# A change to a kernel

A Trainium2 kernel in raw Bass for eight cores. Each change is traced through the code before it is run; then its result is given, and at the end why.

## The inputs

From the reference program:

~~~python
D_MODEL = 1024
BATCH = 1
SEQ = 1024
DEPTH = 1
D_MIX = D_MODEL
CONV_WIDTH = D_MIX // 2
CONV_K = 3
ATTN_HEADS = 8
HEAD_DIM = 64
ATTN_WIDTH = ATTN_HEADS * HEAD_DIM
IDX_HEADS = 8
IDX_DIM = 64
TOPK_MAX = 256
Q_BLOCK = 128
GROUP_DIM = 64
N_GROUPS = D_MIX // GROUP_DIM
NORM_EPS = 1e-6
NEG_INF = -1e30
IN_SPLIT_SIZES = (CONV_WIDTH, CONV_WIDTH, CONV_WIDTH, CONV_WIDTH,
                  ATTN_WIDTH, ATTN_WIDTH, ATTN_WIDTH, ATTN_WIDTH,
                  IDX_HEADS * IDX_DIM, IDX_DIM, IDX_HEADS)
IN_COLS = sum(IN_SPLIT_SIZES)
kernel_name = "hybrid_shortconv_dsa_alibi_adaln"
_drawn_inputs = setup_inputs
def setup_inputs(seed: int = 0) -> dict:
    key = jax.random.key(seed)
    ks = jax.random.split(key, 12)
    f32 = jnp.float32
    x = jax.random.normal(ks[0], (BATCH, SEQ, D_MODEL), f32)
    c = jax.random.normal(ks[1], (BATCH, D_MODEL), f32)
    w_ada = jax.random.normal(ks[2], (DEPTH, D_MODEL, 3 * D_MODEL), f32) * (0.5 * D_MODEL ** -0.5)
    b_ada = jax.random.normal(ks[3], (DEPTH, 3 * D_MODEL), f32) * 0.02
    w_in = jax.random.normal(ks[4], (DEPTH, D_MODEL, IN_COLS), f32) * (D_MODEL ** -0.5)
    conv_w = jax.random.normal(ks[5], (DEPTH, CONV_K, CONV_WIDTH), f32) * (CONV_K ** -0.5)
    conv_b = jax.random.normal(ks[6], (DEPTH, CONV_WIDTH), f32) * 0.02
    idx_k_gain = 1.0 + 0.02 * jax.random.normal(ks[7], (DEPTH, IDX_DIM), f32)
    idx_k_bias = 0.02 * jax.random.normal(ks[8], (DEPTH, IDX_DIM), f32)
    mix_norm_gain = 1.0 + 0.02 * jax.random.normal(ks[9], (DEPTH, D_MIX), f32)
    w_out = jax.random.normal(ks[10], (DEPTH, D_MIX, D_MODEL), f32) * (D_MIX ** -0.5)
    final_gain = 1.0 + 0.02 * jax.random.normal(ks[11], (D_MODEL,), f32)
    return {"x": x, "c": c, "w_ada": w_ada, "b_ada": b_ada, "w_in": w_in,
            "conv_w": conv_w, "conv_b": conv_b, "idx_k_gain": idx_k_gain,
            "idx_k_bias": idx_k_bias, "mix_norm_gain": mix_norm_gain,
            "w_out": w_out, "final_gain": final_gain}
def setup_inputs(seed=0):
    import zlib
    import numpy as np
    out = dict(_drawn_inputs(seed))
    spreads = {}
    factors = {'conv_b': 8.0,
     'idx_k_gain': 4.777,
     'idx_k_bias': 5.523,
     'mix_norm_gain': 8.0,
     'final_gain': 2.824}
    for name, (base, spread) in spreads.items():
        noise = np.random.default_rng([zlib.crc32(name.encode()), seed]).standard_normal(out[name].shape)
        drawn = base * np.exp(spread * noise) if base else spread * noise
        out[name] = __import__('jax').numpy.asarray(drawn.astype(out[name].dtype))
    for name, factor in factors.items():
        out[name] = (out[name] * factor).astype(out[name].dtype)
    return out
~~~

## The kernel

This version passes the check below. Parts that the changes do not touch are left out, as marked.

~~~python
from contextlib import ExitStack
import concourse.bass as bass
from concourse import mybir
CORES = 8
P = 128
S = 1024
DM = 1024
KT = DM // P
NT = S // P
HALF = 512
HD = 64
HEADS = 8
PAIRS = HEADS // 2
GROUPS = HALF // HD
CT = HALF // P
# ... lines 16 to 24 left out
CW = P + HALO
COL = {"cb": 0, "cc": 512, "cx": 1024, "cz": 1536, "q": 2048, "k": 2560, "v": 3072, "az": 3584, "qi": 4096}
COL_KI = 4608
KIW = HD + HEADS
V_C, V_SCALE, V_SHIFT, V_CW, V_CB, V_GAIN, V_KG, V_KB, V_OWN, V_END = 0, 8, 16, 24, 36, 40, 48, 49, 50, 52
# ... lines 30 to 34 left out
ACT = mybir.ActivationFunctionType
# ... lines 36 to 47 stand in the diff
    with ExitStack() as ctx:
# ... lines 49 to 52 left out
        def sem(name):
            return ctx.enter_context(nc.semaphore(name))
        def region(*spec):
# ... lines 56 to 63 stand in the diff
        k_raw, k_sq, z_k, ki_s, qi2, qi_raw, _, over_first = region(
            ("k_raw", [P, S], F32), ("k_sq", [P, NT, HD], F32), ("z_k", [P, NT, HD], F32), ("ki_s", [P, S], F32R),
            ("qi2", [P, PAIRS, 2, 2, P], F32R), ("qi_raw", [P, S], F32), ("before_over", [P, S], F32),
# ... lines 67 to 75 left out
        _, wki_cat, wki_raw, wi_cat, centre, centre_gain = region(
            ("before_wki", [P, 6 * S], F32), ("wki_cat", [P, KT, P], F32R), ("wki_raw", [P, KT, KIW], F32),
            ("wi_cat", [P, KT, 2 * HEADS], F32R), ("centre", [P, 2, HD], F32), ("centre_gain", [P, P], F32))
        _, k2_raw, k2_hi = region(("before_k2", [P, 4 * S], F32), ("k2_raw", [P, SLAB], F32), ("k2_hi", [P, SLAB], F32R))
        _, k2_lo = region(("before_k2_lo", [P, 4 * S], F32), ("k2_lo", [P, SLAB], F32R))
        k_s = sb("k_s", [P, HEADS, S], F32R)
        (ring_raw,) = region(("ring_raw", [P, SLOTS, SLAB], F32))
        ring_lo = sb("ring_lo", [P, SLOTS, SLAB], F32R)
        ring_hi = sb("ring_hi", [P, SLOTS, SLAB], F32R)
        (h_raw,) = region(("h_raw", [P, KT, 2, CW], F32))
        h_own = sb("h_own", [P, KT, 2, CW], F32R)
# ... lines 87 to 90 left out
        (silu_row,) = region(("silu_row", [P, S], F32))
        z_gate = sb("z_gate", [P, 2, HALF], F32)
        ident = sb("ident", [P, P], F32)
        ones = sb("ones", [P, 1], F32)
        vec = sb("vec", [P, V_END], F32)
# ... lines 96 to 99 left out
        silu_c = sb("silu_c", [P, 3, KT], F32)
        half_gain = sb("half_gain", [P, KT], F32)
# ... lines 102 to 127 left out
        y_sq, y_c, o_raw, tap_out = row(late_a, 0), row(late_a, 4), row(late_a, 5), late_a[:, 3, HALF:HALF + P]
        b_v2, b_v = row(late_a, 3), late_a[:, 5, HALF:S]
        conv_in = late_b[:, 0:2, 0:4 * CW].rearrange("p t (a c n) -> p t a c n", a=2, c=2)
        final_gain, x_own, gate_part, gate_all = (rows2(late_b, r) for r in (0, 2, 4, 6))
        result, scaled, fin_sq = rows2(late_a, 0), rows2(late_a, 2), rows2(late_a, 4)
        ps_l = ps("ps_l", [P, 2, S])
        ps_p = ps("ps_p", [P, 2, HALF])
        ps_m = ps("ps_m", [P, 2, HALF])
        vec_in = sem("vec_in")
        x_loaded = [sem(f"x_loaded{i}") for i in range(KT)]
        ki_in = sem("ki_in")
# ... lines 139 to 142 left out
        late_in = sem("late_in")
        stored = [sem("stored0"), sem("stored1")]
        const_step = sem("const_step")
# ... lines 146 to 150 left out
        silu_spread = sem("silu_spread")
# ... lines 152 to 157 left out
        mod_made = sem("mod_made")
# ... lines 159 to 163 left out
        w_low = sem("w_low")
        w_used = sem("w_used")
# ... lines 166 to 169 left out
        centre_scaled = sem("centre_scaled")
        centre_turned = sem("centre_turned")
        centre_done = sem("centre_done")
# ... lines 173 to 176 left out
        ki_z = sem("ki_z")
        ki_turned = sem("ki_turned")
# ... lines 179 to 183 left out
        k_low = sem("k_low")
        qi_copied = sem("qi_copied")
# ... lines 186 to 200 left out
        gate_added = sem("gate_added")
# ... lines 202 to 209 left out
        u_made = sem("u_made")
# ... lines 211 to 216 left out
        selected = sem("selected")
# ... lines 218 to 225 left out
        var_done = sem("var_done")
# ... lines 227 to 234 stand in the diff
        fin_base = sem("fin_base")
# ... lines 236 to 238 left out
        silu_saved = sem("silu_saved")
        own_scaled = sem("own_scaled")
# ... lines 241 to 247 stand in the diff
        own_low = sem("own_low")
# ... lines 249 to 260 left out
        def loaded(name):
            if name in APART:
                return apart_in[APART.index(name)], 16
            i = PLACE[name]
            return w_loaded[i % SLOTS], 16 * (i // SLOTS + 1)
        def part(ring, name, **shape):
            form = "p (k n) -> p k n" if shape else None
            if name == "k2":
# ... lines 269 to 278 stand in the diff
        def in_halves(t):
            return t.rearrange("p (h n) -> p h n", h=2)
# ... lines 281 to 290 left out
        def cols(half):
            return slice(half * HALF, (half + 1) * HALF)
        def bank_of_v(t):
            return ps_m[:, t, :] if t < 2 else ps_l[:, (t - 2) % 4 // 2, cols(t % 2)]
        def doubled(t):
            return t.rearrange("p (g c n) -> p g c n", c=2, n=HD)
# ... lines 297 to 300 left out
        def groups(t):
            return t.rearrange("p (g n) -> p g n", n=HD)
# ... lines 303 to 306 left out
        def _(sp):
            sp.dma_start(vec[:], vecs).then_inc(vec_in, 16)
            def load_x(kt):
                sp.dma_start(x_in[:, kt, :], xt[:, kt, :]).then_inc(x_loaded[kt], 16)
            def load(name):
                i = PLACE[name]
                if i >= SLOTS:
                    before = STREAM[i - SLOTS]
                    if before in SPLIT:
                        sp.wait_ge(w_used, USED[before] + 1)
                    else:
                        sp.wait_ge(gate_added, int(before[1:]) + 1)
                sp.dma_start(ring_raw[:, i % SLOTS, :], stream[i]).then_inc(w_loaded[i % SLOTS], 16)
            def load_ada(a, kt):
# ... lines 321 to 341 stand in the diff
                sp.dma_start(wv_raw[:, 2 * i:2 * i + 2, :], w_v[:, 2 * i:2 * i + 2, :]).then_inc(v_in[i], 16)
            for name in STREAM[PLACE["k3"] + 1:]:
# ... lines 344 to 360 stand in the diff
            for h in range(2):
                sp.wait_ge(stored[h], 16)
        @block.gpsimd
        def _(pool):
            G = nc.gpsimd
# ... lines 366 to 383 left out
            def slab_low(name):
                pool.wait_ge(w_high, SPLIT[name] + 1)
                G.tensor_tensor(part(ring_lo, name), part(ring_raw, name), part(ring_hi, name).bitcast(F32),
                                ALU.subtract).then_inc(w_low, 1)
# ... lines 388 to 401 left out
            link(G.tensor_scalar(score[:], score[:], own[:, 0:1], NEG, ALU.is_lt, ALU.mult))
            G.affine_select(out=score[:, OWN:S], in_=score[:, OWN:S], compare_op=ALU.is_ge, fill=NEG, base=0,
                            pattern=[[-1, P]], channel_multiplier=1).then_inc(const_done, 1)
# ... lines 405 to 410 stand in the diff
                two = slice(2 * i, 2 * i + 2)
                G.tensor_tensor(wv_lo[:, two, :], wv_raw[:, two, :], wv_hi[:, two, :].bitcast(F32),
                                ALU.subtract).then_inc(wv_low, 1)
# ... lines 414 to 417 left out
            pool.wait_ge(v_mm, NT // 2)
            G.memset(gate_part, 0.0).then_inc(gate_cleared, 1)
            G.iota(neg_dist, pattern=[[HALF, 2], [1, HALF]], base=-OWN, channel_multiplier=-1,
                   allow_small_or_imprecise_dtypes=True).then_inc(dist_made, 1)
# ... lines 422 to 428 stand in the diff
                G.tensor_tensor(gate_part, gate_part, part(ring_raw, f"g{k}", k=2, n=HALF), ALU.add).then_inc(gate_added, 1)
# ... lines 430 to 460 left out
            slab_low("cc3")
            slab_low("cx3")
            conv_taps(1)
# ... lines 464 to 471 stand in the diff
            act.wait_ge(vec_in, 16)
            A.activation(silu_c[:, 0, :], vec[:, V_C:V_C + KT], ACT.Tanh, scale=0.5).then_inc(silu_tanh, 1)
            def square(kt):
                act.wait_ge(x_loaded[kt], 16)
                if kt >= 4:
                    act.wait_ge(x_summed, kt - 3)
                A.activation(sq[:, sq_slot(kt), :], x_in[:, kt, :], ACT.Square).then_inc(x_sq, 1)
            def scaled_high(kt):
                act.wait_ge(mod_made, kt + 1)
                A.activation(h_hi[:, kt, :], x_in[:, kt, :], ACT.Copy, scale=mod[:, 0, kt:kt + 1]).then_inc(h_high, 1)
            def slab_high(name):
                act.wait_ge(*loaded(name))
# ... lines 484 to 506 stand in the diff
            A.activation(root[:, 0, :], ps_m[:, 0, 0:NT], ACT.Sqrt, scale=1.0 / DM, bias=eps[:, 0:1]).then_inc(r_root, 1)
            act.wait_ge(r_spread, 1)
            A.activation(in_halves(r_all[:]), ps_m[:], ACT.Copy).then_inc(r_copied, 1)
# ... lines 510 to 513 left out
            def own_shifted(kt):
                if kt == 0:
                    act.wait_ge(own_scaled, 1)
                act.wait_ge(mod_made, KT + kt + 1)
                A.activation(h_raw[:, kt, 0, :], h_raw[:, kt, 0, :], ACT.Identity, scale=mod[:, 0, kt:kt + 1],
                             bias=mod[:, 1, kt:kt + 1]).then_inc(own_made, 1)
            def turned_high(dst, src, turned, done):
                for half in range(2):
                    act.wait_ge(turned, half + 1)
                    A.activation(dst[:, 2 * half:2 * half + 2, :, 0, :], two_pairs(src, half), ACT.Copy).then_inc(done, 1)
            def values_weight_high(i):
                act.wait_ge(v_in[i], 16)
# ... lines 526 to 549 stand in the diff
            act.wait_ge(ki_var, 1)
            A.activation(root_k[:, 0, :], kvar[:], ACT.Sqrt, scale=1.0 / HD, bias=eps[:, 0:1]).then_inc(ki_root, 1)
# ... lines 552 to 565 stand in the diff
                act.wait_ge(scored, i + 1)
                A.activation(bank_of_score(i), bank_of_score(i), ACT.Relu).then_inc(relu_done, 1)
# ... lines 568 to 576 left out
            def value_high(t):
                act.wait_ge(v_mm, t + 1)
                if t == 0:
                    act.wait_ge(rel_added, HEADS)
                A.activation(v_s[:, t, :, 0:HD], groups(bank_of_v(t)), ACT.Copy, scale=root[:, 1, t:t + 1]).then_inc(v_high, 1)
# ... lines 582 to 584 left out
            def gate_slab(k):
                act.wait_ge(*loaded(f"g{k}"))
                A.activation(part(ring_raw, f"g{k}"), part(ring_raw, f"g{k}"), ACT.Copy,
                             scale=silu_c[:, 2, k:k + 1]).then_inc(gate_scaled, 1)
# ... lines 589 to 604 left out
            slab_high("q1")
            slab_high("q2")
            act.wait_ge(w_used, USED["cb3"] + 1)
# ... lines 608 to 617 stand in the diff
            act.wait_ge(bv_summed, 1)
            A.activation(b_v2[0:2, :], ps_p[0:2, 0, :], ACT.Copy).then_inc(bv_taken, 1)
            slab_high("cx1")
# ... lines 621 to 640 left out
            def turned_p_high(h):
                for half in range(2):
                    act.wait_ge(p_turned, 2 * h + half + 1)
# ... lines 644 to 654 stand in the diff
                    last = A.activation(rs[:, 0, 1, h:h + 1], var[:, 1, h:h + 1], ACT.Sqrt, scale=1.0 / HD,
                                        bias=tiny[:, h:h + 1])
                last.then_inc(rs_root, 1)
            def conv_started(t):
                act.wait_ge(u_made, t + 1)
                A.activation(conv_t[:, t * P:(t + 1) * P], u[:, t * CW + 2:t * CW + 2 + P], ACT.Identity,
                             scale=vec[:, V_CW + 2 * CT + t:V_CW + 2 * CT + t + 1],
                             bias=vec[:, V_CB + t:V_CB + t + 1]).then_inc(conv_first, 1)
            for h in range(HEADS):
# ... lines 664 to 666 left out
                if h == 0:
                    slab_high("cc3")
                    slab_high("cx3")
                if h < 2:
# ... lines 671 to 698 stand in the diff
            act.wait_ge(fin_base, 1)
            act.wait_ge(fin_squared, 2)
            A.activation(fin[:, 3:4], fin[:, 1:2], ACT.Sqrt, scale=1.0 / DM, bias=fin[:, 2:3]).then_inc(fin_root, 1)
        @block.vector
        def _(dve):
# ... lines 704 to 715 left out
            def modulate(a, kt, silu):
                dve.wait_ge(ada_in[kt], 16 * (a + 1))
                V.tensor_tensor_reduce(ada[:, kt, :], ada[:, kt, :], silu, 1.0,
                                       vec[:, (V_SCALE, V_SHIFT)[a] + kt:(V_SCALE, V_SHIFT)[a] + kt + 1],
                                       ALU.mult, ALU.add, mod[:, a, kt:kt + 1]).then_inc(mod_made, 1)
            def sum_square(kt):
                dve.wait_ge(x_sq, kt + 1)
                if kt > 1:
                    dve.wait_ge(x_summed, kt - 1)
                V.tensor_tensor(sq[:, 0, :], sq[:, 0, :], sq[:, sq_slot(kt), :], ALU.add).then_inc(x_summed, 1)
            def scaled_low(kt):
                dve.wait_ge(h_high, kt + 1)
# ... lines 728 to 748 stand in the diff
            def keys_low(c):
# ... lines 750 to 753 left out
            def turned_low(dst, src, high, done):
                for half in range(2):
                    dve.wait_ge(high, half + 1)
                    two = slice(2 * half, 2 * half + 2)
                    V.tensor_tensor(dst[:, two, :, 1, :], two_pairs(src, half), dst[:, two, :, 0, :].bitcast(F32),
# ... lines 759 to 788 stand in the diff
            dve.wait_ge(ki_root, 1)
            link(V.reciprocal(root_k[:, 1, :], root_k[:, 0, :]))
            V.tensor_tensor(z_k[:], ki_parts(1), root_k[:, 1, :].unsqueeze(2).to_broadcast([P, NT, HD]),
                            ALU.mult).then_inc(ki_z, 1)
# ... lines 793 to 822 left out
            def queries_scaled():
                dve.wait_ge(w_used, USED["q3"] + 1)
                for half in range(2):
                    four = slice(4 * half, 4 * half + 4)
                    V.tensor_tensor(doubled(q_raw[:, half, :]),
# ... lines 828 to 838 stand in the diff
                link(V.tensor_scalar(junk[:], score[:], cand[:, 0:1].bitcast(F32), 0.0, ALU.is_ge, ALU.add,
# ... lines 840 to 889 left out
            def sum_out(pr):
# ... lines 891 to 903 left out
                for h in (2 * pr, 2 * pr + 1):
                    at = slice(h * HD, (h + 1) * HD)
# ... lines 906 to 908 left out
            def normalise(pr):
                dve.wait_ge(rs_root, pr + 2)
                two = slice(2 * pr, 2 * pr + 2)
                link(V.reciprocal(rs[:, 1, 1, two], rs[:, 0, 1, two]))
                for h in (2 * pr, 2 * pr + 1):
# ... lines 914 to 939 stand in the diff
                    dve.wait_ge(gate_spread, 1)
                    V.tensor_scalar(gate_all, ps_p[:], 1.0, None, ALU.mult).then_inc(gate_copied, 1)
# ... lines 942 to 945 left out
                    conv_norm()
# ... lines 947 to 958 stand in the diff
                dve.wait_ge(out_mm, h + 1)
                link(V.tensor_tensor(result[:, h, :], ps_p[:, h, :], gate_all[:, h, :], ALU.mult))
                V.tensor_tensor(result[:, h, :], result[:, h, :], x_own[:, h, :], ALU.add).then_inc(out_added, 1)
# ... lines 962 to 972 left out
        def _(pe):
            T = nc.tensor
            pe.wait_ge(const_step, 2)
            pe.wait_ge(silu_done, 1)
            for t in range(KT):
# ... lines 978 to 989 stand in the diff
                pe.wait_ge(h_low, kt + 1)
                for half in range(2):
                    dst = ps_l[:, 0, cols(half)]
# ... lines 993 to 996 left out
            def first_keys(c, kt):
                if kt == 0:
                    pe.wait_ge(w_low, SPLIT[f"k{c}"] + 1)
                    if c == 1:
                        pe.wait_ge(centre_done, 1)
                for half in range(2):
# ... lines 1003 to 1027 stand in the diff
                    last.then_inc(x_mm, 1)
            def keys_half(c, half, first=0, last=KT):
                for kt in range(first, last):
                    ins = keys(c, kt, half)
                if half == 1 and last == KT:
                    ins.then_inc(w_used, 1)
            def project_slab(group, i, dst):
                name = f"{group}{i}"
                pe.wait_ge(w_low, SPLIT[name] + 1)
                hi, lo = (part(r, name, k=2, n=HALF) for r in (ring_hi, ring_lo))
                for j in range(2):
                    kt = 2 * i + j
                    T.matmul(dst, own_tok(kt, 1), hi[:, j, :], start=(kt == 0), stop=False)
                    T.matmul(dst, own_tok(kt, 1), lo[:, j, :], start=False, stop=False)
                    last = T.matmul(dst, own_tok(kt, 0), hi[:, j, :], start=False, stop=(kt == KT - 1))
                last.then_inc(w_used, 1)
# ... lines 1044 to 1046 left out
            def turn(dst, src, n=4):
                for t in range(n):
                    last = T.transpose(dst[:, t * P:(t + 1) * P], src[:, t * P:(t + 1) * P], ident[:])
                return last
            def turn_heads(bank, src, half, done):
# ... lines 1052 to 1082 stand in the diff
                dst = ps_p[:, 1, 0:2 * HEADS]
# ... lines 1084 to 1095 stand in the diff
                    pe.wait_ge(k_low, 6)
                elif t == 2:
                    pe.wait_ge(rel_added, HEADS)
# ... lines 1099 to 1103 left out
                for i in range(3 * KT):
                    kt, (h, w) = i // 3, ((h_hi, wv_hi), (h_hi, wv_lo), (h_lo, wv_hi))[i % 3]
                    ins = T.matmul(dst, h[:, kt, tok], w[:, kt, :], start=(i == 0), stop=(i == 3 * KT - 1))
# ... lines 1107 to 1186 left out
            def weigh(h):
# ... lines 1188 to 1194 left out
                for kt in range(NT):
                    if kt % 4 == 0:
                        pe.wait_ge(pt_low, 2 * h + kt // 4 + 1)
                    for half in range(2):
                        last = T.matmul(dst, pt[:, h % 2, half, kt * P:(kt + 1) * P], v_s[:, kt, h, :],
# ... lines 1200 to 1217 stand in the diff
                    logits(h + 2)
# ... lines 1219 to 1230 left out
                if h == 4:
                    pe.wait_ge(gate_copied, 1)
                    pe.wait_ge(conv_tap, 2 * CT)
# ... lines 1234 to 1240 stand in the diff
            project_out(0)
            project_out(1)
            pe.wait_ge(y_made, 1 + 6)
# ... lines 1244 to 1252 stand in the diff
                project_out(KT - 1, [half])
def kernel(x, c, w_ada, b_ada, w_in, conv_w, conv_b, idx_k_gain, idx_k_bias, mix_norm_gain, w_out, final_gain):
# ... lines 1255 to 1261 left out
    x2, w, wa, wo = np.asarray(x)[0], tiles(np.asarray(w_in)[0]), tiles(np.asarray(w_ada)[0]), np.asarray(w_out)[0]
# ... lines 1263 to 1281 left out
    both = np.stack([wa_t[DM:2 * DM].reshape(KT, P, DM), wa_t[0:DM].reshape(KT, P, DM)])
# ... lines 1283 to 1293 left out
    for core in range(CORES):
# ... lines 1295 to 1299 left out
    ins = {n: nc.dram_tensor(n, a.shape, F32, kind="ExternalInput").ap() for n, a in maps[0].items()}
# ... lines 1301 to 1305 left out
~~~

## The check

Each version is built for the chip and then run in the instruction-level simulator with its race detector on. The run must end, and the outputs must be finite and agree with the reference within bounds. A version can fail by a data race, a semaphore race, a deadlock, NaN or inf, wrong values, a read of memory that it has not written, or a refusal by the build. The simulator fills memory that was never written with NaN and refuses most reads of bytes that still belong to an earlier tile.

## Change 1, to the kernel above

~~~diff
--- before.py
+++ after.py
@@ -36,12 +36,11 @@
 SLAB = 1024
 SLOTS = 5
 STREAM = (["k0", "k1"] + [f"qi{i}" for i in range(4)] + ["k3"]
-          + [f"{n}{i}" for n in ("az", "cz", "cb", "q", "g") for i in range(4)]
-          + [n for t in range(CT) for n in (f"cc{t}", f"cx{t}")]
-          + [f"g{i}" for i in range(4, KT)] + [f"wo{i}" for i in (0, 1, 2, 3, 4, 7)])
-APART = ["wo5", "wo6"]
+          + [f"{n}{i}" for n in ("az", "cz", "cb", "q") for i in range(4)] + [f"g{i}" for i in range(KT)]
+          + [n for t in range(CT) for n in (f"cc{t}", f"cx{t}")] + [f"wo{i}" for i in range(3)])
+APART = [f"wo{i}" for i in range(3, KT)]
 PLACE = {n: i for i, n in enumerate(STREAM + APART)}
-SPLIT = {n: i for i, n in enumerate([n for n in STREAM if n[0] not in "gw"] + [f"wo{i}" for i in range(KT)])}
+SPLIT = {n: i for i, n in enumerate(n for n in STREAM if n[0] not in "gw")}
 USED = {n: i for i, n in enumerate(["k0", "k1"] + [f"qi{i}" for i in range(4)] + ["k2"] + list(SPLIT)[6:])}
 TAKEN = {1: 0, 0: 1, 2: 2, 3: 3}
 def build(nc, xt, xo, vecs, w_ki, w_ada, w_v, w_k2, stream, gate_bias, fgain_in, out):
@@ -56,8 +55,7 @@
             with ExitStack() as st:
                 return [sb(name, shape, dt, st) for name, shape, dt in spec]
         late_b, late_a = region(("late_b", [P, KT, S], F32), ("late_a", [P, KT, S], F32))
-        _, yt_hi, yt_lo = region(("before_yt", [P, (2 * KT - 2) * S], F32), ("yt_hi", [P, KT, P], F32R),
-                                 ("yt_lo", [P, KT, P], F32R))
+        _, yt = region(("before_yt", [P, (2 * KT - 2) * S], F32), ("yt", [P, KT, P], F32))
         h_both = sb("h_both", [P, 2, KT, S], F32R)
         h_lo, h_hi = h_both[:, 0], h_both[:, 1]
         (x_in,) = region(("x_in", [P, KT, S], F32))
@@ -227,8 +225,7 @@
         rs_root = sem("rs_root")
         y_made = sem("y_made")
         y_turned = sem("y_turned")
-        y_high = sem("y_high")
-        y_low = sem("y_low")
+        y_ready = sem("y_ready")
         out_mm = sem("out_mm")
         out_added = sem("out_added")
         fin_squared = sem("fin_squared")
@@ -241,7 +238,7 @@
         k2_high = sem("k2_high")
         silu_moved = sem("silu_moved")
         k2_low = sem("k2_low")
-        apart_in = [sem("apart_in0"), sem("apart_in1")]
+        apart_in = [sem(f"apart_in{i}") for i in range(len(APART))]
         u_clear = sem("u_clear")
         own_made = sem("own_made")
         own_high = sem("own_high")
@@ -269,10 +266,9 @@
                 slab = (k2_raw if ring is ring_raw else k2_hi if ring is ring_hi else k2_lo)[:]
             elif name in APART:
                 at = APART.index(name)
-                if ring is ring_hi:
-                    return (h_lo[:, 4:6, HALF:S], h_hi[:, 0:2, HALF:S])[at]
-                r = (2, 6)[at]
-                return (late_b if ring is ring_raw else h_lo)[:, r:r + 2, HALF:S]
+                if at == 4:
+                    return late_a[:, KT - 1, :].rearrange("p (k n) -> p k n", k=2)
+                return (late_b[:, 2:4, HALF:S], late_b[:, 4:6, HALF:S], late_b[:, 6:8, HALF:S], late_a[:, 0:2, HALF:S])[at]
             else:
                 slab = ring[:, PLACE[name] % SLOTS, :]
             return slab.rearrange(form, **shape) if form else slab
@@ -321,21 +317,37 @@
                 if a == 1:
                     sp.wait_ge(mod_made, kt + 1)
                 sp.dma_start(ada[:, kt, :], w_ada[a, kt]).then_inc(ada_in[kt], 16)
+            sp.dma_start(wki_raw[:].rearrange("p k n -> p (k n)"), w_ki).then_inc(ki_in, 16)
+            load_ada(0, 0)
             load_x(0)
-            load_ada(0, 0)
-            sp.dma_start(wki_raw[:].rearrange("p k n -> p (k n)"), w_ki).then_inc(ki_in, 16)
             load("k0")
+            load_ada(0, 1)
             load_x(1)
-            load_ada(0, 1)
             load("k1")
-            for kt in range(2, KT):
-                load_x(kt)
-                load_ada(0, kt)
+            load_ada(0, 2)
+            load_x(2)
+            load_ada(0, 3)
+            load_x(3)
+            load_ada(0, 4)
+            load_ada(0, 5)
+            load_x(4)
+            load_ada(0, 6)
+            load_x(5)
+            load_ada(0, 7)
+            load_x(6)
+            load_x(7)
             sp.dma_start(k2_raw[:], w_k2).then_inc(k2_in, 16)
-            for kt in range(KT):
+            for kt in range(3):
                 load_ada(1, kt)
-            for i in range(4):
-                load(f"qi{i}")
+            load("qi0")
+            load_ada(1, 3)
+            load("qi1")
+            load_ada(1, 4)
+            load_ada(1, 5)
+            load("qi2")
+            load_ada(1, 6)
+            load_ada(1, 7)
+            load("qi3")
             load("k3")
             for i in range(4):
                 sp.wait_ge(mod_made, KT + i + 1)
@@ -344,17 +356,17 @@
                 if name == "g0":
                     sp.wait_ge(gate_cleared, 1)
                     sp.dma_start(gate_part[0:1], gate_bias.rearrange("(a h n) -> a h n", a=1, h=2)).then_inc(bias_in, 16)
-                if name == "cx2":
+                if name == "wo0":
                     sp.wait_ge(v_mm, NT)
+                    sp.wait_ge(selected, 1)
                     for at, apart in enumerate(APART):
                         sp.dma_start(part(ring_raw, apart), stream[PLACE[apart]].rearrange("p (k n) -> p k n", k=2)
                                      ).then_inc(apart_in[at], 16)
-                if name == "wo7":
-                    sp.wait_ge(u_made, CT)
-                    sp.dma_start(x_own, xo.rearrange("p (h n) -> p h n", h=2)).then_inc(late_in, 16)
-                    sp.dma_start(final_gain, fgain_in.rearrange("(a h n) -> a h n", a=1, h=2).to_broadcast([P, 2, HALF])
-                                 ).then_inc(late_in, 16)
                 load(name)
+            sp.wait_ge(u_made, CT)
+            sp.dma_start(x_own, xo.rearrange("p (h n) -> p h n", h=2)).then_inc(late_in, 16)
+            sp.dma_start(final_gain, fgain_in.rearrange("(a h n) -> a h n", a=1, h=2).to_broadcast([P, 2, HALF])
+                         ).then_inc(late_in, 16)
             for h in range(2):
                 sp.wait_ge(out_done, h + 1)
                 sp.dma_start(out[:, h * HALF:(h + 1) * HALF], scaled[:, h, :]).then_inc(stored[h], 16)
@@ -405,6 +417,8 @@
             pool.wait_ge(mod_made, KT + 4)
             for i in range(4):
                 slab_low(f"qi{i}")
+            pool.wait_ge(k2_high, 1)
+            G.tensor_tensor(k2_lo[:], k2_raw[:], k2_hi[:].bitcast(F32), ALU.subtract).then_inc(k2_low, 1)
             slab_low("k3")
             for i in range(4):
                 pool.wait_ge(wv_high, i + 1)
@@ -422,7 +436,7 @@
             for i in range(4):
                 slab_low(f"q{i}")
             pool.wait_ge(bias_in, 16)
-            for k in range(KT // 2):
+            for k in range(KT):
                 pool.wait_ge(gate_scaled, k + 1)
                 if k > 0:
                     pool.wait_ge(gate_added, k)
@@ -464,8 +478,6 @@
             for t in range(2, CT):
                 conv_product(t)
                 conv_taps(t)
-            for i in range(KT):
-                slab_low(f"wo{i}")
         @block.scalar
         def _(act):
             A = nc.scalar
@@ -484,23 +496,25 @@
                 A.activation(part(ring_hi, name), part(ring_raw, name), ACT.Copy).then_inc(w_high, 1)
             act.wait_ge(const_step, 1)
             A.activation(tiny[:, 0:1], eps[:], ACT.Sqrt)
-            square(0)
-            act.wait_ge(silu_spread, 1)
-            A.activation(in_halves(silu_row[:]), ps_m[:], ACT.Copy).then_inc(silu_saved, 1)
-            scaled_high(0)
             act.wait_ge(ki_in, 16)
             A.activation(wki_cat[:, :, 0:HD], wki_raw[:, :, 0:HD], ACT.Copy).then_inc(ki_w_high, 1)
             A.activation(wi_cat[:, :, 0:HEADS], wki_raw[:, :, HD:KIW], ACT.Copy).then_inc(ki_w_high, 1)
+            act.wait_ge(silu_spread, 1)
+            A.activation(in_halves(silu_row[:]), ps_m[:], ACT.Copy).then_inc(silu_saved, 1)
+            act.wait_ge(x_loaded[0], 16)
+            scaled_high(0)
             slab_high("k0")
+            square(0)
             square(1)
             scaled_high(1)
             slab_high("k1")
-            for kt in range(2, KT):
+            for kt in range(2, KT - 2):
                 square(kt)
-                if kt < 6:
-                    scaled_high(kt)
-            scaled_high(6)
-            scaled_high(7)
+                scaled_high(kt)
+            square(KT - 2)
+            square(KT - 1)
+            scaled_high(KT - 2)
+            scaled_high(KT - 1)
             act.wait_ge(k2_in, 16)
             A.activation(k2_hi[:], k2_raw[:], ACT.Copy).then_inc(k2_high, 1)
             act.wait_ge(x_mm, 1)
@@ -526,24 +540,27 @@
                 act.wait_ge(mod_made, KT + 4 + i + 1)
                 two = slice(2 * i, 2 * i + 2)
                 A.activation(wv_hi[:, two, :], wv_raw[:, two, :], ACT.Copy).then_inc(wv_high, 1)
-            for kt in range(3):
+            def own_halves_high(a):
+                act.wait_ge(own_made, 4 * a + 4)
+                four = slice(4 * a, 4 * a + 4)
+                A.activation(h_own[:, four, 1, :], h_raw[:, four, 0, :], ACT.Copy).then_inc(own_high, 1)
+            for kt in range(4):
                 own_shifted(kt)
             act.wait_ge(k_raw_made, 1)
             A.activation(ps_l[:, 0, :], silu_row[:], ACT.Copy).then_inc(silu_moved, 1)
-            own_shifted(3)
             slab_high("qi0")
+            own_halves_high(0)
             keys_high(1)
             slab_high("qi1")
             own_shifted(4)
             own_shifted(5)
+            slab_high("qi2")
             own_shifted(6)
             own_shifted(7)
-            act.wait_ge(own_made, KT)
-            A.activation(h_own[:, :, 1, :], h_raw[:, :, 0, :], ACT.Copy).then_inc(own_high, 1)
+            own_halves_high(1)
             A.activation(shift2[:, :, 0], mod[:, 1, :], ACT.Copy).then_inc(shift_high, 1)
             act.wait_ge(ki_bias, 1)
             A.activation(k_raw[0:HD, :], k_raw[0:HD, :], ACT.Identity, bias=b_ki[0:HD, 0:1]).then_inc(ki_copied, 1)
-            slab_high("qi2")
             act.wait_ge(ki_tok, 1)
             A.activation(k_sq[:], ki_parts(0), ACT.Square).then_inc(ki_sq, 1)
             slab_high("qi3")
@@ -552,14 +569,14 @@
             keys_high(0)
             slab_high("k3")
             values_weight_high(0)
+            act.wait_ge(w_used, USED["qi3"] + 1)
+            A.activation(doubled(qi_raw[:]), groups(ps_p[:, 0, :]).unsqueeze(2).to_broadcast([P, HEADS, 2, HD]),
+                         ACT.Copy).then_inc(qi_copied, 1)
             values_weight_high(1)
             act.wait_ge(ki_turned, 1)
             for half in range(2):
                 A.activation(ki_s[0:HD, cols(half)], ps_l[0:HD, 0, cols(half)], ACT.Identity,
                              bias=vec[0:HD, V_KB:V_KB + 1]).then_inc(ki_high, 1)
-            act.wait_ge(w_used, USED["qi3"] + 1)
-            A.activation(doubled(qi_raw[:]), groups(ps_p[:, 0, :]).unsqueeze(2).to_broadcast([P, HEADS, 2, HD]),
-                         ACT.Copy).then_inc(qi_copied, 1)
             values_weight_high(2)
             turned_high(qi2, ps_p, qi_turned, qi_high)
             for i in range(HEADS):
@@ -608,10 +625,12 @@
             A.activation(c_b[:], ps_p[:, 0, :], ACT.Copy).then_inc(cb_copied, 1)
             slab_high("q3")
             value_high(4)
-            for k in range(KT // 2):
+            for k in range(KT - 3):
+                gate_slab(k)
+            value_high(5)
+            for k in range(KT - 3, KT):
                 gate_slab(k)
             slab_high("cc0")
-            value_high(5)
             slab_high("cx0")
             slab_high("cc1")
             value_high(6)
@@ -644,11 +663,11 @@
                     if h >= 2:
                         act.wait_ge(pv_done, h - 1)
                     A.activation(pt[:, h % 2, 0, cols(half)], ps_l[:, 1, cols(half)], ACT.Copy).then_inc(pt_high, 1)
-            def mixed_high(n, first, last, bank):
+            def mixed(n, first, last, bank):
                 act.wait_ge(y_turned, n + 1)
                 for kt in range(first, last):
-                    A.activation(yt_hi[:, kt, :], bank[:, (kt - first) * P:(kt - first + 1) * P], ACT.Copy,
-                                 scale=half_gain[:, kt:kt + 1]).then_inc(y_high, 1)
+                    A.activation(yt[:, kt, :], bank[:, (kt - first) * P:(kt - first + 1) * P], ACT.Copy,
+                                 scale=half_gain[:, kt:kt + 1]).then_inc(y_ready, 1)
             def attention_root(pr):
                 act.wait_ge(var_done, 2 * (pr + 1) + (1 if pr >= 2 else 0))
                 for h in (2 * pr, 2 * pr + 1):
@@ -671,28 +690,17 @@
                     conv_copy(h + 2)
                 if h < CT:
                     conv_started(h)
-                if h == 3:
-                    slab_high("wo0")
-                    slab_high("wo1")
-                if h == 4:
-                    slab_high("wo2")
-                    slab_high("wo3")
-                if h == 5:
-                    slab_high("wo4")
-                    slab_high("wo5")
                 if h == 6:
                     act.wait_ge(var_done, 1 + 4)
                     A.activation(rs[:, 0, 0, :], var[:, 0, :], ACT.Sqrt, scale=1.0 / HD, bias=eps[:, 0:1]).then_inc(rs_root, 1)
                     attention_root(0)
                     attention_root(1)
-                    slab_high("wo6")
             attention_root(2)
-            mixed_high(0, 0, CT, ps_p[:, 0, :])
-            mixed_high(1, CT, CT + 2, ps_l[:, 1, 0:HALF])
-            slab_high("wo7")
+            mixed(0, 0, CT, ps_l[:, 0, 0:HALF])
+            mixed(1, CT, CT + 2, ps_l[:, 1, 0:HALF])
             attention_root(3)
-            mixed_high(2, CT + 2, CT + 3, ps_l[:, 1, HALF:])
-            mixed_high(3, CT + 3, KT, ps_m[:, 0, :])
+            mixed(2, CT + 2, CT + 3, ps_l[:, 1, HALF:])
+            mixed(3, CT + 3, KT, ps_m[:, 0, :])
             for h in range(2):
                 act.wait_ge(out_added, h + 1)
                 A.activation(fin_sq[:, h, :], result[:, h, :], ACT.Square, accum_out=fin[:, h:h + 1]).then_inc(fin_squared, 1)
@@ -728,21 +736,29 @@
                 V.scalar_tensor_tensor(h_lo[:, kt, :], x_in[:, kt, :], mod[:, 0, kt:kt + 1], h_hi[:, kt, :].bitcast(F32),
                                        ALU.mult, ALU.subtract).then_inc(h_low, 1)
             silu_bank = ps_m[:].rearrange("p a n -> p (a n)")
+            dve.wait_ge(const_step, 7)
+            V.tensor_scalar(centre_gain[:], centre_gain[:], vec[:, V_KG:V_KG + 1], None, ALU.mult).then_inc(centre_scaled, 1)
             dve.wait_ge(silu_saved, 1)
             modulate(0, 0, silu_bank)
             scaled_low(0)
-            dve.wait_ge(const_step, 7)
-            V.tensor_scalar(centre_gain[:], centre_gain[:], vec[:, V_KG:V_KG + 1], None, ALU.mult).then_inc(centre_scaled, 1)
-            for kt in range(1, KT):
-                modulate(0, kt, silu_bank if kt < 6 else silu_row[:])
-                if kt < KT - 1:
-                    sum_square(kt)
+            dve.wait_ge(centre_turned, 1)
+            V.tensor_scalar(centre[:, 1, :], ps_p[:, 1, 0:HD], 1.0, None, ALU.mult).then_inc(centre_done, 1)
+            for kt in range(1, 4):
+                modulate(0, kt, silu_bank)
                 scaled_low(kt)
-                if kt == 3:
-                    dve.wait_ge(centre_turned, 1)
-                    V.tensor_scalar(centre[:, 1, :], ps_p[:, 1, 0:HD], 1.0, None, ALU.mult).then_inc(centre_done, 1)
-                if kt == KT - 2:
-                    sum_square(KT - 1)
+                sum_square(kt)
+            modulate(0, 4, silu_bank)
+            modulate(0, 5, silu_bank)
+            scaled_low(4)
+            sum_square(4)
+            modulate(0, 6, silu_bank)
+            scaled_low(5)
+            sum_square(5)
+            modulate(0, 7, silu_bank)
+            sum_square(6)
+            scaled_low(6)
+            sum_square(7)
+            scaled_low(7)
             def keys_scaled(c):
                 dve.wait_ge(w_used, USED[f"k{c}"] + 1)
                 V.tensor_tensor(bank_of_k(c), bank_of_k(c), in_halves(r_all[:]), ALU.mult).then_inc(k_scaled, 1)
@@ -759,30 +775,34 @@
                                     ALU.subtract).then_inc(done, 1)
             def shift(kt, silu=silu_row[:]):
                 modulate(1, kt, silu)
+            def own_halves_low(a):
+                dve.wait_ge(own_high, a + 1)
+                four = slice(4 * a, 4 * a + 4)
+                V.tensor_tensor(h_own[:, four, 0, :], h_raw[:, four, 0, :], h_own[:, four, 1, :].bitcast(F32),
+                                ALU.subtract).then_inc(own_low, 1)
             shift(0)
-            shift(1)
             dve.wait_ge(r_root, 1)
             V.reciprocal(root[:, 1, :], root[:, 0, :]).then_inc(r_inverse, 1)
-            dve.wait_ge(k2_high, 1)
-            V.tensor_tensor(k2_lo[:], k2_raw[:], k2_hi[:].bitcast(F32), ALU.subtract).then_inc(k2_low, 1)
+            shift(1)
             shift(2)
+            shift(3)
             dve.wait_ge(r_copied, 1)
             V.tensor_tensor(h_raw[:, :, 0, :], x_in[:, :, OWN - HALO:S],
                             r_all[:, OWN - HALO:S].unsqueeze(1).to_broadcast([P, KT, CW]), ALU.mult).then_inc(own_scaled, 1)
             dve.wait_ge(ki_mm, 1)
             dve.wait_ge(own_scaled, 1)
             V.tensor_tensor(k_raw[:], ps_l[:, 0, :], r_all[:], ALU.mult).then_inc(k_raw_made, 1)
-            shift(3)
             keys_scaled(1)
             dve.wait_ge(silu_moved, 1)
-            for kt in range(4, KT):
-                shift(kt, ps_l[:, 0, :])
+            shift(4, ps_l[:, 0, :])
+            shift(5, ps_l[:, 0, :])
             keys_low(1)
+            own_halves_low(0)
+            shift(6, ps_l[:, 0, :])
+            shift(7, ps_l[:, 0, :])
             dve.wait_ge(ki_bias_mm, 1)
             V.tensor_scalar(b_ki[0:HD, :], ps_l[0:HD, 0, 0:1], 1.0, None, ALU.mult).then_inc(ki_bias, 1)
-            dve.wait_ge(own_high, 1)
-            V.tensor_tensor(h_own[:, :, 0, :], h_raw[:, :, 0, :], h_own[:, :, 1, :].bitcast(F32),
-                            ALU.subtract).then_inc(own_low, 1)
+            own_halves_low(1)
             keys_scaled(0)
             dve.wait_ge(ki_sq, 1)
             V.tensor_reduce(kvar[:], k_sq[:], axis=mybir.AxisListType.X, op=ALU.add).then_inc(ki_var, 1)
@@ -828,11 +848,6 @@
                                     groups(ps_p[:, 1, :])[:, four, :].unsqueeze(2).to_broadcast([P, 4, 2, HD]),
                                     head_scale[:, four].unsqueeze(2).unsqueeze(3).to_broadcast([P, 4, 2, HD]),
                                     ALU.mult).then_inc(q_scaled, 1)
-            def gate_sum(k):
-                dve.wait_ge(*loaded(f"g{k}"))
-                dve.wait_ge(gate_added, k)
-                V.scalar_tensor_tensor(gate_part, part(ring_raw, f"g{k}", k=2, n=HALF), silu_c[:, 2, k:k + 1], gate_part,
-                                       ALU.mult, ALU.add).then_inc(gate_added, 1)
             link(V.memset(cand[:], 0))
             def bisect(i):
                 junk = over_first if i <= 2 else over
@@ -914,26 +929,14 @@
                     at = slice(h * HD, (h + 1) * HD)
                     V.scalar_tensor_tensor(y_a[:, at], o_raw[:, at], rs[:, 1, 1, h:h + 1], z_gate[:, 0, at], ALU.mult,
                                            ALU.mult).then_inc(y_made, 1)
-            def mixed_low(first, last, bank):
-                dve.wait_ge(y_high, last)
-                for kt in range(first, last):
-                    V.scalar_tensor_tensor(yt_lo[:, kt, :], bank[:, (kt - first) * P:(kt - first + 1) * P],
-                                           half_gain[:, kt:kt + 1], yt_hi[:, kt, :].bitcast(F32), ALU.mult,
-                                           ALU.subtract).then_inc(y_low, 1)
             value_low(7)
             turned_low(q2, ps_m, q_high, q_low)
             mask(0)
             mask(1)
-            gate_sum(4)
             for h in range(HEADS):
                 turned_p_low(h)
                 if h + 2 < HEADS:
                     mask(h + 2)
-                if h == 0:
-                    gate_sum(5)
-                if h == 1:
-                    gate_sum(6)
-                    gate_sum(7)
                 if h in (2, 4):
                     sum_out(h // 2 - 1)
                 if h == 3:
@@ -947,12 +950,8 @@
             normalise(0)
             normalise(1)
             normalise(2)
-            mixed_low(0, CT, ps_p[:, 0, :])
             sum_out(3)
-            mixed_low(CT, CT + 2, ps_l[:, 1, 0:HALF])
-            mixed_low(CT + 2, CT + 3, ps_l[:, 1, HALF:])
             normalise(3)
-            mixed_low(CT + 3, KT, ps_m[:, 0, :])
             dve.wait_ge(late_in, 32)
             dve.wait_ge(gate_copied, 1)
             for h in range(2):
@@ -978,12 +977,15 @@
                 last = T.matmul(ps_m[:, t // 4, t % 4 * P:(t % 4 + 1) * P], silu_c[:, 2, t:t + 1].to_broadcast([P, P]),
                                 ident[:], start=True, stop=True)
             last.then_inc(silu_spread, 1)
-            def keys(c, kt, half):
+            def keys(c, kt, half, parts=(0, 1)):
                 hi, lo = (part(r, f"k{c}", k=KT, n=P)[:, kt, :] for r in (ring_hi, ring_lo))
                 dst = bank_of_k(c)[:, half, :]
-                T.matmul(dst, hi, h_hi[:, kt, cols(half)], start=(kt == 0), stop=False)
-                T.matmul(dst, hi, h_lo[:, kt, cols(half)], start=False, stop=False)
-                return T.matmul(dst, lo, h_hi[:, kt, cols(half)], start=False, stop=(kt == KT - 1))
+                if 0 in parts:
+                    T.matmul(dst, hi, h_hi[:, kt, cols(half)], start=(kt == 0), stop=False)
+                    ins = T.matmul(dst, hi, h_lo[:, kt, cols(half)], start=False, stop=False)
+                if 1 in parts:
+                    ins = T.matmul(dst, lo, h_hi[:, kt, cols(half)], start=False, stop=(kt == KT - 1))
+                return ins
             def index_key(kt):
                 if kt == 0:
                     pe.wait_ge(ki_w_low, 1)
@@ -1003,25 +1005,21 @@
                     last = keys(c, kt, half)
                 if kt == KT - 1:
                     last.then_inc(w_used, 1)
+            pe.wait_ge(centre_scaled, 1)
+            T.transpose(ps_p[:, 1, 0:HD], centre_gain[0:HD, :], ident[0:HD, 0:HD]).then_inc(centre_turned, 1)
             for kt in range(KT):
                 index_key(kt)
                 first_keys(0, kt)
-                if kt == 0:
-                    pe.wait_ge(centre_scaled, 1)
-                    T.transpose(ps_p[:, 1, 0:HD], centre_gain[0:HD, :], ident[0:HD, 0:HD]).then_inc(centre_turned, 1)
                 if kt == KT - 1:
                     pe.wait_ge(r_inverse, 1)
                     for t in range(NT):
                         last = T.matmul(ps_m[:, t // 4, t % 4 * P:(t % 4 + 1) * P],
                                         root[:, 1, t:t + 1].to_broadcast([P, P]), ident[:], start=True, stop=True)
                     last.then_inc(r_spread, 1)
-                if kt == 1:
-                    first_keys(1, 0)
-                if kt >= 1:
-                    first_keys(1, kt)
-                if kt == 6:
+                first_keys(1, kt)
+                if kt == KT - 2:
                     pe.wait_ge(x_summed, KT - 1)
-                    pe.wait_ge(mod_made, 6)
+                    pe.wait_ge(mod_made, KT)
                     pe.wait_ge(silu_saved, 1)
                     for t in range(NT):
                         last = T.matmul(ps_m[:, 0, t:t + 1], sq[:, 0, t * P:(t + 1) * P], ones[:, 0:1], start=True, stop=True)
@@ -1052,31 +1050,32 @@
                 for h in range(4):
                     last = T.transpose(bank[:, half, h * P:(h + 1) * P], src[:, half, h * P:(h + 1) * P], ident[:])
                 last.then_inc(done, 1)
+            def keys_parts(c, half, which, first=0, last=KT):
+                for kt in range(first, last):
+                    ins = keys(c, kt, half, (which,))
+                return ins
             pe.wait_ge(r_copied, 1)
-            pe.wait_ge(k2_low, 1)
-            keys_half(2, 0)
-            keys_half(2, 1, 0, 2)
+            pe.wait_ge(k2_high, 1)
+            keys_parts(2, 0, 0)
+            keys_parts(2, 1, 0, 0, 4)
+            pe.wait_ge(own_low, 1)
+            pe.wait_ge(k_low, 2)
+            project_slab("qi", 0, ps_p[:, 0, :])
+            project_slab("qi", 1, ps_p[:, 0, :])
             pe.wait_ge(mod_made, 2 * KT)
             pe.wait_ge(k_raw_made, 1)
             for kt in range(KT):
                 last = T.matmul(ps_l[0:HD, 0, 0:1], wki_raw[:, kt, 0:HD], mod[:, 1, kt:kt + 1], start=(kt == 0),
                                 stop=(kt == KT - 1))
             last.then_inc(ki_bias_mm, 1)
-            keys_half(2, 1, 2, 4)
+            keys_parts(2, 1, 0, 4, 6)
+            pe.wait_ge(own_low, 2)
+            project_slab("qi", 2, ps_p[:, 0, :])
             pe.wait_ge(ki_copied, 1)
             for t in range(NT):
                 last = T.matmul(ps_l[:, 0, t * P:(t + 1) * P], k_raw[:, t * P:(t + 1) * P],
                                 centre[:].rearrange("p a n -> p (a n)"), start=True, stop=True)
             last.then_inc(ki_tok, 1)
-            pe.wait_ge(own_low, 1)
-            pe.wait_ge(k_low, 2)
-            project_slab("qi", 0, ps_p[:, 0, :])
-            project_slab("qi", 1, ps_p[:, 0, :])
-            project_slab("qi", 2, ps_p[:, 0, :])
-            pe.wait_ge(ki_z, 1)
-            for t in range(NT):
-                last = T.transpose(ps_l[0:HD, 0, t * P:(t + 1) * P], z_k[:, t, :], ident[:])
-            last.then_inc(ki_turned, 1)
             project_slab("qi", 3, ps_p[:, 0, :])
             pe.wait_ge(ki_w_low, 2)
             for kt in range(KT):
@@ -1084,12 +1083,19 @@
                 T.matmul(dst, own_tok(kt, 1), wi_cat[:, kt, :], start=(kt == 0), stop=False)
                 last = T.matmul(dst[:, 0:HEADS], own_tok(kt, 0), wi_cat[:, kt, 0:HEADS], start=False, stop=(kt == KT - 1))
             last.then_inc(wi_mm, 1)
-            keys_half(2, 1, 4, 5)
+            keys_parts(2, 1, 0, 6, 8)
+            pe.wait_ge(k2_low, 1)
+            keys_parts(2, 0, 1, 0, 4)
             pe.wait_ge(qi_copied, 1)
             turn_heads(ps_p, in_halves(qi_raw[:]), 0, qi_turned)
             pe.wait_ge(wi_taken, 1)
             turn_heads(ps_p, in_halves(qi_raw[:]), 1, qi_turned)
-            keys_half(2, 1, 5, KT)
+            pe.wait_ge(ki_z, 1)
+            for t in range(NT):
+                last = T.transpose(ps_l[0:HD, 0, t * P:(t + 1) * P], z_k[:, t, :], ident[:])
+            last.then_inc(ki_turned, 1)
+            keys_parts(2, 0, 1, 4, KT)
+            keys_parts(2, 1, 1).then_inc(w_used, 1)
             def value_passes(t):
                 if t == 0:
                     pe.wait_ge(wv_low, 4)
@@ -1200,18 +1206,13 @@
                                         start=(kt == 0 and half == 0), stop=(kt == NT - 1 and half == 1))
                 last.then_inc(pv_done, 1)
             def project_out(kt, halves=(0, 1)):
-                pe.wait_ge(w_low, SPLIT[f"wo{kt}"] + 1)
-                pe.wait_ge(y_low, max(kt + 1, CT))
-                hi, lo = (part(r, f"wo{kt}", k=2, n=HALF) for r in (ring_hi, ring_lo))
+                pe.wait_ge(*loaded(f"wo{kt}"))
+                pe.wait_ge(y_ready, kt + 1)
+                slab = part(ring_raw, f"wo{kt}", k=2, n=HALF)
                 for half in halves:
-                    dst = ps_p[:, half, :]
-                    T.matmul(dst, yt_hi[:, kt, :], hi[:, half, :], start=(kt == 0), stop=False)
-                    T.matmul(dst, yt_hi[:, kt, :], lo[:, half, :], start=False, stop=False)
-                    last = T.matmul(dst, yt_lo[:, kt, :], hi[:, half, :], start=False, stop=(kt == KT - 1))
+                    last = T.matmul(ps_p[:, half, :], yt[:, kt, :], slab[:, half, :], start=(kt == 0), stop=(kt == KT - 1))
                     if kt == KT - 1:
                         last.then_inc(out_mm, 1)
-                if kt < KT - 1 and halves[-1] == 1:
-                    last.then_inc(w_used, 1)
             for h in range(HEADS):
                 turn_p(h)
                 if h + 2 < HEADS:
@@ -1234,7 +1235,7 @@
                     turn(ps_p[:, 1, :], conv_t).then_inc(conv_turned, 1)
                 if h == 7:
                     pe.wait_ge(y_made, 1)
-                    turn(ps_p[:, 0, :], y_c).then_inc(y_turned, 1)
+                    turn(ps_l[:, 0, 0:HALF], y_c).then_inc(y_turned, 1)
             weigh(HEADS - 1)
             pe.wait_ge(y_made, 1 + 4)
             turn(ps_l[:, 1, 0:HALF], y_a, 2).then_inc(y_turned, 1)
@@ -1244,9 +1245,9 @@
             turn(ps_l[:, 1, HALF:], y_a[:, 2 * P:], 1).then_inc(y_turned, 1)
             project_out(2)
             project_out(CT - 1)
-            project_out(CT)
             pe.wait_ge(y_made, 1 + 8)
             turn(ps_m[:, 0, :], y_a[:, 3 * P:], 1).then_inc(y_turned, 1)
+            project_out(CT)
             project_out(CT + 1)
             for half in range(2):
                 project_out(KT - 2, [half])
~~~

### Trace

1. Hunks in order.
- Stream tables: g0..g7 become contiguous; wo0..2 stay streamed, wo3..7 become APART; wo leaves SPLIT.
- `yt` replaces `yt_hi`/`yt_lo`; `y_ready` replaces `y_high`/`y_low`; there are five `apart_in`.
- `part`: wo3..5 go to `late_b` rows 2:8 right halves, wo6 to `late_a` rows 0:2 right halves, wo7 to all of `late_a` row 7.
- SP: load order; APART loads move to `wo0`, after `v_mm` NT and `selected` 1; `x_own` goes last.
- Pool: makes `k2_lo`, all eight gate sums, no wo splits.
- ACT: early order, `h_own` in halves, qi copy earlier, `mixed`.
- DVE: early order, own halves, no gate sums, no `mixed_low`.
- PE: split k2 passes, moved qi and index-key work, fp32 `project_out`, `y_c` turned into `ps_l[:, 0, 0:HALF]`.

2. Stream slots. The new STREAM has 7+16+8+8+3 = 42 entries: g0 is 23, g7 30, cc0 31, cx3 38, wo0..2 39..41. g0 (slot 3) follows cb3 and waits on `w_used`. g5 (28) follows g0 and waits `gate_added` 1. cc2 (35) follows g7 and waits 8. wo0 follows cx1, wo1 cc2, wo2 cx2, all in SPLIT, so every reuse has a wait. USED is unchanged up to k2 and `list(SPLIT)[6:]` begins at k3; PE increments in the order k0, k1, qi0..3, k2, which matches.

3. Gates. ACT scales k = 0..7, Pool adds k = 0..7 with `pool.wait_ge(gate_scaled, k + 1)` and `gate_added, k`. Does `gate_slab(4)` hang? g4 waits for q3 used; ACT has already run `slab_high("q3")`, and Pool runs q0..q3 low before the gate loop. PE's order there is left out, but no printed edge runs back to `value_high(5)`.

4. Early trips. At kt=1 DVE runs modulate, `scaled_low(1)`, `sum_square(1)`; ACT has done squares 0 and 1. `square(4)` needs `x_summed` 1, `square(7)` needs 4, given by `sum_square(4)` after `scaled_low(4)`, whose `h_high` 5 precedes square(5). At the end x_sq 8 serves `sum_square(7)`. Modulates 6 and 7 now read `ps_m`; PE overwrites it only after `pe.wait_ge(mod_made, KT)`, which covers modulate(0,7).

5. `centre_gain` now reads `vec` before `silu_saved`. Lines 704 to 715 are left out, so an earlier DVE wait on the vec load cannot be confirmed; nothing printed shows a missing one.

6. Own halves. `own_halves_high(0)` waits `own_made` 4, after mod_made 12, and DVE runs shifts 0..3 first. Shifts 4 and 5 precede `keys_low(1)`; ACT reaches `own_shifted(6)` and DVE's `shift(6)` follows `own_halves_low(0)`, whose `own_high` 1 is already given. This advances. The `ki_bias` matmul into `ps_l` bank 0 waits `mod_made` 2*KT, so the silu copy there has been read.

7. k2. The two region calls both put `k2_raw` and `k2_lo` 4*S in, so `k2_lo` appears to overwrite `k2_raw` in place, with operands at equal addresses. PE's part 0 reads only `k2_hi`; part 1 waits `k2_low`. `start` falls at kt=0 of part 0 in each bank and `stop` at kt=7 of part 1. The accumulation rule holds per bank: the Trainium skill's PSUM page says only the first matmul clears the bits, and the two halves are separate banks.

8. Index-key turn. PE now waits `wi_taken` before it makes `ki_turned`. Would DVE wait on `ki_high` before giving `wi_taken`? That would be a cycle, because ACT makes `ki_high` after `ki_turned`. Lines 793 to 822 are left out, so this stays an open risk.

9. Tail. `project_out` feeds fp32 `yt` and fp32 slabs, N=512, one bank. fp32 matmul operands already occur with `sq` and `wki_raw`. `y_ready` counts 0..7 in ACT order; PE waits kt+1. ACT's `mixed(1)` needs y_made 5, from conv_norm and normalise(0) and (1), before attention_root(3); no cycle. At h=7 `turn_p(7)` precedes the y_c turn; the bank's earlier reader is in left-out lines.

10. The APART destinations. `late_b` and `late_a` lie over `h_lo` and `h_hi`; `v_mm` NT frees the projections' reads. Printed left-half users in `late_b` rows 2 to 7 are x_own (rows 2, 3), gate_part (4, 5), gate_all (6, 7), disjoint from wo3..5. wo6 is disjoint from `result` by halves. wo7, however, takes row 7 whole, columns 0..1023, where `yt_lo` sat before, written at the very end.

11. What else could lie in the left half of row 7? Pool writes `G.iota(neg_dist, pattern=[[HALF, 2], [1, HALF]]` right after the `v_mm` NT//2 wait, beside `gate_part`. The form is two rows of HALF, and the wait is that of a buffer over tokens 0..511. Its definition is left out, so its place is an inference. `late_b` rows 0..7 are claimed by conv_in, x_own, gate_part and gate_all. `late_a` rows 0 to 5 hold y_sq, b_v2, y_c and o_raw. The remaining pair is rows 6 and 7, which would put `neg_dist[:, 1, :]` at `late_a[:, 7, 0:HALF]`.

12. Following that: if the distances were read by `mask(0)`..`mask(7)`, the last would be issued in trip h=5. SP issues wo7 after `sp.wait_ge(v_mm, NT)` and `sp.wait_ge(selected, 1)`. `selected` ends the bisection, whose loop is set up before the masks. The stream waits before it reach only `w_used` of cc1. Nothing printed orders the DMA write of row 7 behind masks 0..7. The old `yt_lo` writes came on DVE after all masks and after `mixed_low`'s wait for `y_high`, so that alias was safe before.

13. Weighing. The printed queues mostly advance and the counts agree. Two places hang on unseen lines: the wi_taken order, and the full-row wo7 load at `selected`. The second is better supported, by elimination of rows, and would be an unordered DMA write against DVE reads. The forecast is a data race on `late_a` row 7, with real room for a pass if the distances live elsewhere.

Verdict before the run: it fails with a data race (chance of passing: 46 in 100).

### Result

The version passed the check. It also gave the right result on a Trainium2 chip.

## Why change 1 passed

A near version failed with a data race:

~~~text
PsumBankConflict: PSUM bank conflict (core 0): PE WRITE(ps_p) and the earlier Activation READ(ps_p) both use PSUM bank 4, partitions 0-31, and nothing orders them: the earlier instruction is Activation instruction #161 and engine PE is only synchronized with Activation instructions through #158.
Prior Instruction I-773 : ACT Activation out=[dt.float32@yt_set+384:[[1024, 128], [1, 128]]] in=[dt.float32@ps_p_set+384:[[1024, 128], [1, 128]], 0, dt.float32@half_gain_set+3:[[8, 128], [1, 1]], 0] func=ActivationFunctionType.Copy  update:S[y_ready]++1
[cut]
~~~

From that version to this one:

~~~diff
--- before.py
+++ after.py
@@ -697,5 +697,5 @@
                     attention_root(1)
             attention_root(2)
-            mixed(0, 0, CT, ps_p[:, 0, :])
+            mixed(0, 0, CT, ps_l[:, 0, 0:HALF])
             mixed(1, CT, CT + 2, ps_l[:, 1, 0:HALF])
             attention_root(3)
@@ -1236,5 +1236,5 @@
                 if h == 7:
                     pe.wait_ge(y_made, 1)
-                    turn(ps_p[:, 0, :], y_c).then_inc(y_turned, 1)
+                    turn(ps_l[:, 0, 0:HALF], y_c).then_inc(y_turned, 1)
             weigh(HEADS - 1)
             pe.wait_ge(y_made, 1 + 4)
~~~

The riskiest place is the first write of `project_out(0)` into `ps_p[:, 0, :]`. The original waited `pe.wait_ge(y_low, max(kt + 1, CT))`. Since `mixed_low` itself waited for `y_high` 4, this covered both engines' reads of the `y_c` transpose in that bank. The new wait, `pe.wait_ge(y_ready, kt + 1)`, lets PE start at `y_ready` 1, while ACT may still be reading the next three transposed blocks.

It holds because the transpose now lands elsewhere: `turn(ps_l[:, 0, 0:HALF], y_c)`, read by `mixed(0, 0, CT, ps_l[:, 0, 0:HALF])`. PE then writes `ps_p` and ACT reads `ps_l`, different banks. That bank's latest printed occupant before it, the gate spread, is covered by `pe.wait_ge(gate_copied, 1)`. The earlier readers of `ps_l[:, 0, 0:HALF]` stand in left-out lines; the clean run reports no conflict there.

The near version kept both lines on `ps_p[:, 0, :]`. Its message names ACT #161 reading offset 384 with `half_gain_set+3`, so kt=3, while PE is synchronized only through #158. Four consecutive activations make #158 kt=0, exactly what `y_ready` 1 proves.

The deciding rule comes from the Trainium skill's PSUM page and the message: two engines on one bank and quadrant must be ordered. Both runs of this version, simulator and chip, passed.

The trace in hindsight. Step 12 went wrong, and step 11's argument does not carry its conclusion. "The remaining pair is rows 6 and 7" assumed each row has one owner. The printed views share rows over time: `result` starts at row 0 of `late_a`, where `y_sq` also sits, and `final_gain` starts at row 0 of `late_b`, where `conv_in` sits. Elimination therefore places nothing, and the proposed DMA race on row 7 had no printed support. The clean run reports no such race. Step 13 then called this place "better supported, by elimination of rows" and forecast the race from it, so its weighing falls with that argument and step 12.

Step 9 came to the real risk, "`y_ready` counts 0..7 in ACT order; PE waits kt+1", but never asked what else occupies `ps_p` when PE starts at count 1. Comparing the removed `max(kt + 1, CT)` with the moved transpose would have shown that the weaker wait is safe only because of the move. Calling the counts 0..7 is also loose: `y_ready` reaches 8, for kt 0..7.

Step 8's possible cycle through `wi_taken` did not occur. The stream arithmetic of step 2 recounts correctly.

To carry over. When a wait for a whole group of PSUM reads is relaxed to a wait for the first of them, check that the waiting engine's output bank is not the bank still being read.
